# A change to a kernel

A Trainium2 kernel in raw Bass. Each change is traced through the code before it is run; then its result is given, and at the end why.

## The inputs

From the reference program:

~~~python
D_MODEL = 1024
BATCH = 1
SEQ = 512
DEPTH = 1
HEAD_DIM = 64
ROPE_THETA = 10000.0
NORM_EPS = 1e-6
NEG_INF = -1e30
DIFF_HEADS = 4
DIFF_V_DIM = 2 * HEAD_DIM
DIFF_WIDTH = DIFF_HEADS * DIFF_V_DIM
Q_BLOCK = 128
NSA_HEADS = 8
NSA_KV_GROUPS = 2
NSA_HEADS_PER_GROUP = NSA_HEADS // NSA_KV_GROUPS
NSA_WIDTH = NSA_HEADS * HEAD_DIM
KV_COLS = NSA_KV_GROUPS * HEAD_DIM
CMP_BLOCK = 32
CMP_STRIDE = 16
CMP_HIDDEN = 4 * HEAD_DIM
SLC_BLOCK = 64
SLC_TOPK = 16
WINDOW = 512
NSA_Q_BLOCK = 64
N_BRANCHES = 3
MIX_WIDTH = DIFF_WIDTH + NSA_WIDTH
IN_COLS = 2 * DIFF_HEADS * 2 * HEAD_DIM + DIFF_WIDTH + NSA_WIDTH + 6 * KV_COLS + NSA_HEADS * N_BRANCHES
D_FF = ((8 * D_MODEL + 3 * 256 - 1) // (3 * 256)) * 256
DEPTH_2 = 2
N_EVEN = (DEPTH_2 + 1) // 2
N_ODD = DEPTH_2 // 2
D_CONV_A = D_MODEL // 2
N_FOX_HEADS = (D_MODEL // 2) // HEAD_DIM
D_FOX = N_FOX_HEADS * HEAD_DIM
SHORT_CONV_WIDTH = 3
CONFORMER_CONV_WIDTH = 31
BLOCK_Q = 128
_FF_RAW = -(-8 * D_MODEL // 3)
OFF_GB = 0
def setup_inputs(seed=0):
    out = dict(first_inputs(seed))
    for name, value in second_inputs(seed + 1).items():
        if name != "x":
            out[name + "_2"] = value
    return out
def setup_inputs(seed=0):
    import zlib
    import numpy as np
    out = dict(_drawn_inputs(seed))
    spreads = {}
    factors = {'lambda_q2': 8.0,
     'k_cmp_pos': 8.0,
     'b_pw1_2': 5.798,
     'b_dw_2': 3.237,
     'ln_b_2': 6.635,
     'b_pw2_2': 3.814}
    for name, (base, spread) in spreads.items():
        noise = np.random.default_rng([zlib.crc32(name.encode()), seed]).standard_normal(out[name].shape)
        drawn = base * np.exp(spread * noise) if base else spread * noise
        out[name] = jnp.asarray(drawn.astype(out[name].dtype))
    for name, factor in factors.items():
        out[name] = (out[name] * factor).astype(out[name].dtype)
    return out
~~~

## The kernel

This version passes the check below. Parts that the changes do not touch are left out, as marked.

~~~python
import math
from contextlib import ExitStack, contextmanager
import numpy as np
import concourse.bass as bass
from concourse import mybir
P = 128
S = 512
D = 1024
KC = D // P
NB = S // P
HD = 64
F = 2816
FC = F // P
CMP_STRIDE, CMP_LEN = 16, 32
NCMP = (S - CMP_LEN) // CMP_STRIDE + 1
# ... lines 16 to 19 left out
UNIT, DOWN_UNIT = 8, FC // 2
SLOTS, RAW = 4, 4
# ... lines 22 to 32 left out
_A, _B = A_UNITS + KC, len(B_ORDER) + KC
_FFN = 2 * FC + 2 * KC
NORMS_AT = [_A, _A + _FFN, _A + _FFN + _B, _A + 2 * _FFN + _B, _A + 2 * _FFN + _B + 3 * KC, _A + 3 * _FFN + _B + 3 * KC]
# ... lines 36 to 60 left out
class Count:
    def __init__(self):
        self.base, self.reg, self.per = {}, None, {}
    def now(self, name, more=0):
        value = self.base.get(name, 0) + more
        return self.reg * self.per[name] + value if self.reg is not None and name in self.per else value
    def take(self, name, n=1):
        self.base[name] = self.base.get(name, 0) + n
        return self.now(name)
    @contextmanager
    def loop(self, engine, times, **per):
        start = dict(self.base)
        with engine.Fori(0, times) as i:
            self.reg, self.per = i, per
            yield i
        for name, value in self.base.items():
            assert value - start.get(name, 0) == per.get(name, 0), name
            self.base[name] = start.get(name, 0) + times * (value - start.get(name, 0))
        self.reg, self.per = None, {}
# ... lines 80 to 89 left out
def two_blocks(nc, xt, cols_in, tabs_in, angles_in, w8, w11, out, stop):
    ctx = ExitStack()
    with ctx:
        def sb(name, shape, dt=F32, where=None):
            return (where or ctx).enter_context(nc.sbuf_tensor(name, shape, dt))
        def sem(name):
            return ctx.enter_context(nc.semaphore(name))
# ... lines 97 to 99 left out
        ones = sb("ones", [P, P])
# ... lines 101 to 103 left out
        squares = sb("squares", [P, 2, S])
        total = sb("total", [P, S])
        scale_row = sb("scale_row", [P, S])
# ... lines 107 to 109 left out
        tmp = sb("tmp", [P, 2, S])
# ... lines 111 to 120 left out
        h_hi = sb("h_hi", [P, KC, S], F32R, region)
        region.close()
        m_ffn = sb("m_ffn", [P, KC, S])
# ... lines 124 to 129 left out
        m_mix = sb("m_mix", [P, KC, S], F32, region)
# ... lines 131 to 182 left out
        psum = ctx.enter_context(nc.psum_tensor("psum", [P, 8, 512], F32))
        STAT_ROW, STAT_COL = 6, 7
        rot, ident = tabs[:, TAB["rot"]:TAB["rot"] + P], tabs[:, TAB["ident"]:TAB["ident"] + P]
        weights_landed = [sem(f"weights_landed_{j}") for j in range(RAW)]
        x_landed = [sem(f"x_landed_{j}") for j in range(4)]
        cols_landed, tabs_landed, decay_landed, stored = (
# ... lines 189 to 196 stand in the diff
        evacuated, summed, col_scaled, col_ready, row_ready = (
            sem(s) for s in ("evacuated", "summed", "col_scaled", "col_ready", "row_ready"))
        post_scaled, h_low = sem("post_scaled"), sem("h_low")
        set_up, rope_cos, rope_added, angles_scaled, partner_read = (
            sem(s) for s in ("set_up", "rope_cos", "rope_added", "angles_scaled", "partner_read"))
        conv_chunk, glu_low, taps_split = sem("conv_chunk"), sem("glu_low"), sem("taps_split")
        blocks_added, blocks_low, hid_low, cmp_step, cmp_weighed, cmp_done = (
            sem(s) for s in ("blocks_added", "blocks_low", "hid_low", "cmp_step", "cmp_weighed", "cmp_done"))
        maxed, combined, coef_step, turned_dve, row_done, diff_step = (
            sem(s) for s in ("maxed", "combined", "coef_step", "turned_dve", "row_done", "diff_step"))
        hidden, hidden_low, mix_step, forget_step, conv_step, centred, normed = (
            sem(s) for s in ("hidden", "hidden_low", "mix_step", "forget_step", "conv_step", "centred", "normed"))
        glu_high, diag_ready = sem("glu_high"), sem("diag_ready")
        h_high, squared, rooted, lam_exped, gates_ready = (
            sem(s) for s in ("h_high", "squared", "rooted", "lam_exped", "gates_ready"))
        blocks_high, hid_silu, hid_high, cmp_exped, cmp_turned = (
            sem(s) for s in ("blocks_high", "hid_silu", "hid_high", "cmp_exped", "cmp_turned"))
        exped, turned_act, diff_squared, diff_rooted = (
            sem(s) for s in ("exped", "turned_act", "diff_squared", "diff_rooted"))
        silu_ready, hidden_high, forget_act, sigmoid_ready, ln_silu = (
            sem(s) for s in ("silu_ready", "hidden_high", "forget_act", "sigmoid_ready", "ln_silu"))
        def col(name, j=0, n=1):
            return cols[:, bass.ds(j + COL[name], n)]
# ... lines 220 to 255 left out
        def _(sp):
# ... lines 257 to 259 left out
            def load(tiles, source, i, j):
                slot = j % RAW
                if n.base.get("units_split", 0) + 1 > RAW:
                    sp.wait_ge(units_split, n.now("units_split", 1 - RAW))
                n.take("units_split")
                sp.dma_start(raw[:, slot, 0:tiles * P], source[i]).then_inc(weights_landed[slot], 16)
            for tiles, count in SEGMENTS:
# ... lines 267 to 273 left out
                times, rest = divmod(count - peel, SLOTS)
                phase = n.base.get("units_split", 0)
                first = at[tiles] + peel
                with n.loop(sp, times, units_split=SLOTS) as i:
                    for j in range(SLOTS):
                        load(tiles, source, i * SLOTS + (first + j), phase + j)
                for j in range(rest):
                    load(tiles, source, first + times * SLOTS + j, phase + j)
                at[tiles] += count
            if stop == 99:
                for c in range(KC):
                    sp.wait_ge(x_ready, 5 * KC + c + 1)
# ... lines 286 to 288 left out
        def _(pool):
            n = Count()
            def split(tiles, j):
                slot, w = j % SLOTS, tiles * P
                pool.wait_ge(weights_landed[j % RAW], n.take(f"landed_{j % RAW}", 16))
                if n.base.get("units", 0) >= SLOTS:
                    pool.wait_ge(unit_done, n.now("units", 1 - SLOTS))
                pool.sem_inc(unit_taken, 1)
                nc.gpsimd.tensor_scalar(w_hi[:, slot, 0:w], raw[:, j % RAW, 0:w], 1.0, 1.0, ALU.mult, ALU.mult)\
                    .then_inc(high_split, 1)
                pool.wait_ge(high_split, n.take("units"))
# ... lines 300 to 306 stand in the diff
            for tiles, count in SEGMENTS:
                cuts = [at + SLOTS for at in NORMS_AT[:-1] if u < at + SLOTS <= u + count]
                for at in cuts:
                    ends.append((tiles, at, True))
# ... lines 311 to 313 left out
            for tiles, end, norm_after in ends:
                count = end - n.base.get("units", 0)
                peel = SLOTS if n.base.get("units", 0) == 0 else 0
                for j in range(peel):
                    split(tiles, j)
                times, rest = divmod(count - peel, SLOTS)
                phase = n.base.get("units", 0)
                per = {f"landed_{j}": 16 * SLOTS // RAW for j in range(RAW)}
                if times:
                    with n.loop(pool, times, units=SLOTS, **per):
# ... lines 324 to 331 left out
        def _(pe):
# ... lines 333 to 337 left out
            def next_unit():
                slot = n.base.get("units_split", 0) % SLOTS
                pe.wait_ge(units_split, n.take("units_split"))
                return [lambda t, w=w: w[:, slot, t * P:(t + 1) * P] for w in (w_hi, w_lo)]
            def next_bank():
                g = n.base.get("group", 0)
                if g >= 4:
                    pe.wait_ge(evacuated, n.now("group", -3))
                n.take("group")
                return g % 4
            def feature_unit(h, tiles=UNIT, first=True, last=True, bank=None, width=S, k_wait=None):
                w = next_unit()
                for t in range(tiles):
                    if k_wait is not None:
                        pe.wait_ge(h_low, k_wait + t + 1)
                    mm = three(psum[:, bank, 0:width], [w[0](t), w[1](t)], h(t), first and t == 0,
                               last and t == tiles - 1)
# ... lines 355 to 372 stand in the diff
                    mm = pe.matmul(psum[:, STAT_ROW, b * P:(b + 1) * P], scale_col[:, b:b + 1].to_broadcast([P, P]),
                                   ident, start=True, stop=True)
                mm.then_inc(row_spread, 1)
            def first_unit():
                bank = next_bank()
                w = next_unit()
                for t in range(UNIT):
                    pe.wait_ge(h_low, n.take("h_low"))
# ... lines 381 to 388 stand in the diff
                if r >= 2:
                    pe.wait_ge(partner_read, r - 1)
                if partnered_chunk(name) == "rope":
                    mm = pe.matmul(psum[:, 4 + r % 2, :], rot, tmp[:, r % 2, :], start=True, stop=True)
                else:
                    for b in range(NB):
                        mm = pe.transpose(psum[:, 4 + r % 2, b * P:(b + 1) * P], tmp[:, r % 2, b * P:(b + 1) * P], ident)
                mm.then_inc(partnered, 1)
# ... lines 397 to 408 left out
            def w_out():
                start = n.base["h_low"]
                n.take("h_low", KC)
                for u in range(KC):
# ... lines 413 to 418 stand in the diff
                with n.loop(pe, times, units_split=4, group=4):
                    for u in range(4):
                        feature_unit(h_of, bank=next_bank())
                pe.wait_ge(hidden_low, n.take("hidden_low", FC))
                with n.loop(pe, 2, units_split=8, group=4):
                    for c in range(4):
                        bank = next_bank()
                        for half in range(2):
                            feature_unit(lambda t: [g_hi[:, half * DOWN_UNIT + t, :], g_lo[:, half * DOWN_UNIT + t, :]],
# ... lines 428 to 433 stand in the diff
                first_score = np.cumsum([0] + [scores_of(r) for r in rows]).tolist()
                def turned_before(r, what):
                    return sum((row[3] in TURNED_BY_ACT) == (what == "act") for row in rows[:r + 1])
# ... lines 437 to 440 left out
                for t in range(len(rows) + LAG_MIX):
                    if t < len(rows):
                        i = rows[t][3]
                        for m in range(scores_of(rows[t])):
# ... lines 445 to 447 left out
                            pe.matmul(psum[:, s % 4, 0:(i + 1) * P], query(rows[t], m), keys(rows[t], m),
                                      start=True, stop=False)
                            pe.matmul(psum[:, s % 4, i * P:(i + 1) * P], ident16[:], causal16[:],
                                      start=False, stop=True).then_inc(scored, 1)
                    r = t - LAG_TURN
                    if 0 <= r < len(rows):
# ... lines 454 to 459 left out
                        for j in range(rows[r][3] + 1):
                            mm = pe.transpose(psum[:, 4 + r % 2, j * P:(j + 1) * P], e[:, 0, r % 4, j * P:(j + 1) * P],
                                              ident)
                        mm.then_inc(transposed, 1)
                    r = t - LAG_MIX
                    if 0 <= r < len(rows):
# ... lines 466 to 469 left out
                        for j in range(rows[r][3] + 1):
                            mm = pe.matmul(psum[:, 6 + r % 2, 0:width], t_out[:, r % 3, j, :], values(rows[r], j),
# ... lines 472 to 478 left out
            def turn_outputs(o, chunks, done):
                for c in range(chunks):
                    if c >= 4:
                        pe.wait_ge(h_low, done + c - 3)
                    for b in range(NB):
                        mm = pe.transpose(psum[:, 4 + c % 4, b * P:(b + 1) * P], o[:, b, c * P:(c + 1) * P], ident)
                    mm.then_inc(o_turned, 1)
            def compression(name):
# ... lines 487 to 501 left out
                for g in range(2):
                    part = slice(g * NCMP, (g + 1) * NCMP)
                    for m in range(2):
                        mm = three(psum[0:NCMP, bank, HD + g * HD:2 * HD + g * HD],
                                   [hid_hi[:, 2 + m, part], hid_lo[:, 2 + m, part]],
                                   [w[0](2 + m)[:, 0:HD], w[1](2 + m)[:, 0:HD]], m == 0, m == 1)
                mm.then_inc(unit_done, 1)
                return True
            def cmp_attention(j):
                if j == 0:
                    pe.wait_ge(set_up, 2)
                    pe.matmul(psum[:, 3, 0:2], ones[0:HD, :], lam[0:HD, 0:2], start=True, stop=True).then_inc(lam_summed, 1)
# ... lines 514 to 516 left out
                if j < CMP_FROM or i >= NB:
                    return
                if step == 0:
# ... lines 520 to 524 left out
                    for head in range(8):
                        g = head // 4
                        mm = pe.matmul(psum[:, 6 + g, 32 * (head % 4):32 * (head % 4) + NCMP],
                                       nqk[HD * g:HD * g + HD, head % 4, i * P:(i + 1) * P],
                                       k_cmp[HD * g:HD * g + HD, g * NCMP:(g + 1) * NCMP], start=True, stop=True)
                    mm.then_inc(cmp_scored, 1)
                elif step == 1:
                    pe.wait_ge(cmp_weighed, i + 1)
                    for g in range(2):
                        mm = pe.transpose(psum[:, 6, g * P:(g + 1) * P], e_ring[:, 0, i, g * P:(g + 1) * P], ident)
                    mm.then_inc(cmp_transposed, 1)
                else:
                    pe.wait_ge(cmp_turned, i + 1)
                    for g in range(2):
# ... lines 539 to 544 stand in the diff
            if stop == 2:
                return
            attention(diff_rows() + nsa_rows(), e_ring, t_ring)
            pe.wait_ge(row_done, n.now("rows"))
# ... lines 549 to 553 left out
            swiglu()
# ... lines 555 to 559 left out
            pe.wait_ge(row_done, n.now("rows"))
# ... lines 561 to 564 left out
            swiglu()
            if stop == 6:
                return
            def conv(j):
                pe.wait_ge(glu_low, j + 1)
                for k in range(TAPS):
                    pe.wait_ge(diag_ready, 2 * (j * TAPS + k + 1))
                    three(psum[:, 4 + j, :], [diag_hi[:, k, :], diag_lo[:, k, :]],
                          [glu_hi[:, j, k:k + S], glu_lo[:, j, k:k + S]], k == 0, k == TAPS - 1)\
                        .then_inc(tap_used, 1)
# ... lines 575 to 579 left out
            for c in range(KC):
                pe.wait_ge(conv_chunk, c + 1)
                add_columns(y_dw[:, CONV_ORDER[c], :], c == 0, c == KC - 1)
            row_stat()
            for c in range(KC):
                pe.wait_ge(squared, n.take("squared"))
                add_columns(squares[:, c % 2, :], c == 0, c == KC - 1)
# ... lines 587 to 590 left out
            swiglu()
        @block.scalar
        def _(act):
            n = Count()
            def copy(out_ap, in_ap, **kw):
                return nc.scalar.activation(out_ap, in_ap, ACT.Copy, **kw)
            def square(j, source, of_x):
                if j >= 2 and of_x:
                    act.wait_ge(column_added, n.base.get("column_added", 0) + j - 1)
                elif j >= 2:
# ... lines 601 to 639 stand in the diff
                    n.take("evacuated")
                    act.wait_ge(hidden, n.take("hidden"))
                    copy(g_hi[:, f, :], squares[:, 1, :]).then_inc(hidden_high, 1)
                chunk(0)
                chunk(1)
# ... lines 645 to 651 stand in the diff
                for t in range(len(rows) + LAG_TURN + 1):
                    if t < len(rows):
                        i = rows[t][3]
                        if t >= 4:
                            act.wait_ge(transposed, base["rows"] + t - 3)
                        for m in range(scores_of(rows[t])):
                            s = first_score[t] + m
                            act.wait_ge(maxed, base["scored"] + s + 1)
                            nc.scalar.activation(e[:, m, t % 4, 0:(i + 1) * P], psum[:, s % 4, 0:(i + 1) * P], ACT.Exp,
                                                 bias=maxima[:, s:s + 1], accum_out=sums[:, s:s + 1]).then_inc(exped, 1)
                    r = t - LAG_TURN
                    if 0 <= r < len(rows) and rows[r][3] in TURNED_BY_ACT:
# ... lines 664 to 667 left out
                        copy(t_out[:, r % 3, 0:rows[r][3] + 1, :].rearrange("p b q -> p (b q)"), psum[:, 4 + r % 2, 0:w])\
# ... lines 669 to 672 left out
            def turn_outputs(chunks, scale, first):
                for c in range(chunks):
                    act.wait_ge(o_turned, n.take("o_turned"))
                    kw = dict(scale=subln_s[:, 0:1]) if scale and c < 4 else {}
                    copy(h_hi[:, first + c, :], psum[:, 4 + c % 4, :], **kw).then_inc(h_high, 1)
            for j in range(4):
                act.dma_start(x[:, 2 * j:2 * j + 2, :], xt[:, 2 * j:2 * j + 2, :]).then_inc(x_landed[j], 16)
# ... lines 680 to 689 stand in the diff
            nc.scalar.activation(lam[:, 2:4], psum[:, 3, 0:2], ACT.Exp).then_inc(lam_exped, 1)
            for kind in range(2):
                act.wait_ge(blocks_added, 8 * (kind + 1))
                copy(blocks_hi[:, kind, :, :], blocks[:, kind, :, :]).then_inc(blocks_high, 1)
# ... lines 694 to 698 left out
            copy(hid_hi[:], hid_s[:]).then_inc(hid_high, 1)
            for i in range(NB):
# ... lines 701 to 703 left out
                copy(t_ring[:, 0, 2 * (i % 2):2 * (i % 2) + 2, :].rearrange("p b q -> p (b q)"), psum[:, 6, 0:256])\
# ... lines 705 to 708 left out
            def diff_norm(t):
                if t == 24:
                    act.wait_ge(row_done, 16)
                    nc.scalar.activation(m_ffn[:, 0:4, :], o_all[:, :, 0:4 * P], ACT.Square).then_inc(diff_squared, 1)
                if t == 30:
                    act.wait_ge(diff_step, 3)
# ... lines 715 to 725 stand in the diff
            act.wait_ge(forget_step, 4)
            nc.scalar.activation(forget[:, 3, :], forget[:, 2, :], ACT.Exp, scale=-1.0).then_inc(forget_act, 1)
            act.wait_ge(forget_act, 1)
            nc.scalar.activation(forget[:, 4, :], forget[:, 3, :], ACT.Ln, bias=1.0).then_inc(forget_act, 1)
# ... lines 730 to 733 left out
            for c in range(4):
                act.wait_ge(mix_step, 5 * (c + 1))
                if c == 0:
                    act.wait_ge(unit_done, NORMS_AT[1] + len(B_ORDER))
# ... lines 738 to 748 stand in the diff
            def gate(c):
                act.wait_ge(evacuated, n.take("evacuated"))
                nc.scalar.activation(squares[:, 0, :], tmp[:, 0, :], ACT.Sigmoid, bias=col("b_pw1", c + KC)).then_inc(sigmoid_ready, 1)
                n.take("evacuated")
            def diagonals(j, first, last):
                for k in range(first, last):
                    if j:
                        act.wait_ge(tap_used, k + 1)
                    copy(diag_hi[:, k, :], ident, scale=col("w_dw", CONV_PE[j] * TAPS + k)).then_inc(diag_ready, 1)
                    copy(diag_lo[:, k, :], ident, scale=taps_lo[:, j * TAPS + k:j * TAPS + k + 1]).then_inc(diag_ready, 1)
            act.wait_ge(taps_split, 2)
            for c, share in enumerate((10, 20, 26, TAPS)):
                gate(c)
                if c in CONV_PE:
                    act.wait_ge(conv_step, 1 + 2 * TAPS + c - 1)
                    copy(glu_hi[:, c - 2, :], glu[:, c, :]).then_inc(glu_high, 1)
# ... lines 765 to 771 left out
            for c in range(KC):
                act.wait_ge(centred, c + 1)
                if c >= 2:
                    act.wait_ge(column_added, n.base["column_added"] + KC + c - 1)
                nc.scalar.activation(squares[:, c % 2, :], y_dw[:, c, :], ACT.Square).then_inc(squared, 1)
            n.take("column_added", 2 * KC)
            roots()
            for c in range(KC):
                act.wait_ge(normed, c + 1)
                if c >= 2:
                    act.wait_ge(h_low, 6 * KC + c - 1)
                nc.scalar.activation(squares[:, c % 2, :], tmp[:, c % 2, :], ACT.Silu, scale=col("ln_g", c),
                                     bias=col("ln_b", c)).then_inc(ln_silu, 1)
# ... lines 785 to 795 stand in the diff
            n = Count()
            v = nc.vector
            def clear_total():
                v.memset(total[:], 0.0).then_inc(summed, 1)
                n.take("summed")
            def add_square(c):
                dve.wait_ge(squared, n.take("squared"))
                dve.wait_ge(summed, n.now("summed"))
                v.tensor_tensor(total[:], total[:], squares[:, c, :], ALU.add).then_inc(summed, 1)
                n.take("summed")
# ... lines 806 to 818 stand in the diff
                dve.wait_ge(row_ready, n.take("row_ready"))
            def low_part(c, pre):
                dve.wait_ge(h_high, n.take("h_high"))
                v.scalar_tensor_tensor(h_lo[:, c, :], x[:, c, :], col(pre, c), h_hi[:, c, :].bitcast(F32),
                                       ALU.mult, ALU.subtract).then_inc(h_low, 1)
                n.take("h_low")
            def norm(m, post, pre):
                for c in range(KC + 1):
# ... lines 827 to 834 stand in the diff
                if pre:
                    stat(EPS_RMS, True)
            def group(u=1):
                bank = n.base.get("evacuated", 0) % 4
# ... lines 839 to 860 stand in the diff
                    v.tensor_tensor(tmp[:, 0, :], group(), scale_row[:], ALU.mult).then_inc(evacuated, 1)
                    v.tensor_tensor(tmp[:, 1, :], group(), scale_row[:], ALU.mult).then_inc(evacuated, 1)
                    dve.wait_ge(silu_ready, n.take("silu_ready"))
                    dve.wait_ge(evacuated, n.now("evacuated"))
                    v.tensor_tensor(squares[:, 1, :], squares[:, 0, :], tmp[:, 1, :], ALU.mult).then_inc(hidden, 1)
                    dve.wait_ge(hidden_high, n.take("hidden_high"))
                    v.tensor_tensor(g_lo[:, f, :], squares[:, 1, :], g_hi[:, f, :].bitcast(F32), ALU.subtract)\
                        .then_inc(hidden_low, 1)
                chunk(0)
                chunk(1)
# ... lines 871 to 877 stand in the diff
                for t in range(len(rows) + LAG_MIX + 1):
                    if t < len(rows):
                        for m in range(scores_of(rows[t])):
                            s = first_score[t] + m
                            dve.wait_ge(scored, base["scored"] + s + 1)
                            v.tensor_reduce(maxima[:, s:s + 1], psum[:, s % 4, 0:(rows[t][3] + 1) * P], AX, ALU.max, negate=True)\
                                .then_inc(maxed, 1)
                    r = t - 2
                    if 0 <= r < len(rows) and rows[r][0] == "diff":
# ... lines 887 to 894 left out
                        v.scalar_tensor_tensor(e[:, 0, r % 4, 0:w], e[:, 1, r % 4, 0:w], coef[:, s:s + 1], e[:, 0, r % 4, 0:w],
                                               ALU.mult, ALU.add).then_inc(combined, 1)
# ... lines 897 to 905 left out
                    if 0 <= r < len(rows):
# ... lines 907 to 911 left out
                        place = mixed_place(rows[r])
# ... lines 913 to 956 left out
            def partner(name, at):
                r = n.base.get("partners", 0)
                ropes = n.base.get("ropes", 0)
                if partnered_chunk(name) == "rope":
                    scale = HD ** -0.5 if name[1] == "q" else 1.0
# ... lines 962 to 975 left out
                else:
                    dve.wait_ge(partnered, r + 1)
                    c = int(name[-1]) if name[-1].isdigit() else 0
                    place = {"dv": v_diff[:, :, c * P:(c + 1) * P], "vs": v_nsa[:, 0, :, :], "vw": v_nsa[:, 1, :, :],
# ... lines 980 to 983 left out
            def split_blocks(kind):
# ... lines 985 to 987 left out
                for g in range(2):
                    half = slice(g * HD, (g + 1) * HD)
                    tokens = nqk[half, 4 + kind, :].rearrange("p (n s) -> p n s", s=CMP_STRIDE)
                    for parity in range(2):
                        for a in range(2):
                            place = blocks[parity * HD:(parity + 1) * HD, kind, 8 * a:8 * a + 8, g * NCMP:(g + 1) * NCMP]
# ... lines 994 to 1032 left out
            for j, name in enumerate(A_ORDER):
# ... lines 1034 to 1061 left out
                if j >= CMP_FROM and i < NB and step == 2:
                    dve.wait_ge(cmp_mixed, i + 1)
                    v.tensor_copy(o_all[:, i, 4 * P:D], psum[:, 7, :]).then_inc(cmp_done, 1)
            partner(A_ORDER[-1], len(A_ORDER) - 1)
            dve.wait_ge(cmp_done, NB)
            if stop == 2:
                return
            def diff_norm(t):
                o = o_all[:, :, 0:4 * P].rearrange("p b (h e) -> p b h e", h=4)
                sixteen = [diff_ms[:, j, :].rearrange("p (b h) -> p b h", b=NB) for j in range(4)]
                if t == 26:
                    dve.wait_ge(diff_squared, 1)
                    v.tensor_reduce(diff_ms[:, 0, :], m_ffn[:, 0:4, :].rearrange("p b (h e) -> p (b h) e", h=4), AX, ALU.add)\
                        .then_inc(diff_step, 1)
                if t == 27:
                    dve.wait_ge(diff_step, 1)
                    v.tensor_scalar(diff_ms[:, 3, :], diff_ms[:, 0, :], 1.0 / P, EPS_RMS, ALU.mult, ALU.add).then_inc(diff_step, 1)
                    dve.wait_ge(diff_step, 2)
                    v.tensor_copy(diff_ms[:, 1, :], diff_ms[:, 3, :]).then_inc(diff_step, 1)
                if t == 31:
# ... lines 1082 to 1084 left out
                    dve.wait_ge(row_done, 16)
                    for b in range(NB):
                        part = o_all[:, b, 0:4 * P].rearrange("p (h e) -> p h e", h=4)
                        ins = v.tensor_tensor(part, part, diff_ms[:, 3, 4 * b:4 * b + 4].unsqueeze(2).to_broadcast([P, 4, P]), ALU.mult)
# ... lines 1089 to 1095 stand in the diff
            swiglu(m_ffn)
            norm(m_ffn, "ffn_post", "mix_pre_0")
            if stop == 4:
                return
            for j, name in enumerate(B_ORDER):
                which, c = name.rstrip("0123"), int(name[-1]) if name != "f" else 0
                bank = group()
                if which == "f":
                    v.tensor_tensor(forget[:, 0, :], bank[0:8, :], scale_row[0:8, :], ALU.mult).then_inc(evacuated, 1)
                    dve.wait_ge(evacuated, n.now("evacuated"))
                    v.tensor_scalar(forget[:, 1, :], forget[:, 0, :], cols[0:8, COL["b_forget"]:COL["b_forget"] + 1], None, ALU.add)\
# ... lines 1107 to 1115 left out
                    v.tensor_tensor_scan(forget[:, 3, :], ones[0:8, 0:1].to_broadcast([8, S]), forget[:, 1, :], 0.0,
                                         ALU.mult, ALU.add).then_inc(forget_step, 1)
                    v.memset(padded[:, 0:2], 0.0)
                    n.take("set")
                elif which == "v":
                    dve.wait_ge(mix_step, n.now("mix_step"))
                    v.tensor_tensor(tmp[:, n.now("raws") % 2, :], bank, scale_row[:], ALU.mult).then_inc(evacuated, 1)
                    n.take("raws")
                elif which in ("gc", "xa"):
                    if c:
                        dve.wait_ge(mix_step, n.now("mix_step"))
                    v.tensor_tensor(tmp[:, int(which == "xa"), :], bank, scale_row[:], ALU.mult).then_inc(evacuated, 1)
                elif which == "gb":
                    dve.wait_ge(evacuated, n.now("evacuated", -1))
                    v.tensor_tensor(padded[:, 2:S + 2], tmp[:, 0, :], tmp[:, 1, :], ALU.mult).then_inc(mix_step, 1)
                    dve.wait_ge(mix_step, n.take("mix_step"))
                    v.tensor_tensor(tmp[:, 0, :], bank, scale_row[:], ALU.mult).then_inc(evacuated, 1)
                    w = [col("w_short", 3 * c + k) for k in range(3)]
                    v.tensor_scalar(squares[:, 0, :], padded[:, 0:S], w[0], None, ALU.mult).then_inc(mix_step, 1)
# ... lines 1135 to 1138 left out
                    v.scalar_tensor_tensor(squares[:, 0, :], padded[:, 2:S + 2], w[2], squares[:, 1, :], ALU.mult, ALU.add)\
                        .then_inc(mix_step, 1)
                    dve.wait_ge(mix_step, n.take("mix_step"))
                    dve.wait_ge(evacuated, n.now("evacuated"))
                    v.tensor_tensor(y_conv[:, c, :], squares[:, 0, :], tmp[:, 0, :], ALU.mult).then_inc(mix_step, 1)
                    n.take("mix_step")
                elif which in ("q", "k"):
# ... lines 1146 to 1148 left out
                    place = q_fox if which == "q" else k_fox
                    scale = HD ** -0.5 if which == "q" else 1.0
                    for half in range(2):
                        part = slice(half * HD, (half + 1) * HD)
                        ins = v.scalar_tensor_tensor(place[0:HD, 2 * c + half, :], bank[part, :], scale, scale_row[part, :],
# ... lines 1154 to 1156 left out
                    partner(B_ORDER[j - 1], j - 1)
            for c in range(4):
                dve.wait_ge(h_high, n.take("h_high"))
                v.tensor_tensor(h_lo[:, c, :], y_conv[:, c, :], h_hi[:, c, :].bitcast(F32), ALU.subtract).then_inc(h_low, 1)
# ... lines 1161 to 1167 stand in the diff
            swiglu(m_ffn)
            norm(m_ffn, "ffn_post_0", "mix_pre_1")
            if stop == 6:
                return
# ... lines 1172 to 1177 left out
            def conformer_chunk(c, on_pe=False):
                v.tensor_tensor(tmp[:, 0, :], group(), scale_row[:], ALU.mult).then_inc(evacuated, 1)
                v.tensor_tensor(tmp[:, 1, :], group(), scale_row[:], ALU.mult).then_inc(evacuated, 1)
                dve.wait_ge(sigmoid_ready, n.take("sigmoid_ready"))
                dve.wait_ge(evacuated, n.now("evacuated"))
                v.scalar_tensor_tensor(glu[:, c, TAPS - 1:TAPS - 1 + S], tmp[:, 1, :], col("b_pw1", c), squares[:, 0, :], ALU.add, ALU.mult)\
# ... lines 1184 to 1191 left out
                for k in range(1, TAPS):
                    dve.wait_ge(conv_step, n.take("conv_step"))
                    v.scalar_tensor_tensor(y_dw[:, c, :], glu[:, c, k:k + S], col("w_dw", c * TAPS + k), y_dw[:, c, :],
                                           ALU.mult, ALU.add).then_inc(conv_chunk if k == TAPS - 1 else conv_step, 1)
# ... lines 1196 to 1199 left out
            with n.loop(dve, 2, unit_done=4, evacuated=4, sigmoid_ready=2, conv_step=2 * TAPS) as i:
                conformer_chunk(i * 2 + 4)
                conformer_chunk(i * 2 + 5)
            for j, c in enumerate(CONV_PE):
                dve.wait_ge(tap_used, (j + 1) * TAPS)
                v.tensor_scalar(y_dw[:, c, :], psum[:, 4 + j, :], col("b_dw", c), None, ALU.add).then_inc(conv_chunk, 1)
            dve.wait_ge(column_added, n.take("column_added", KC))
            v.tensor_scalar(scale_col[:], psum[:, STAT_COL, 0:NB], 1.0 / D, None, ALU.mult).then_inc(col_ready, 1)
            row()
            dve.wait_ge(conv_chunk, KC)
            for c in range(KC):
                v.tensor_tensor(y_dw[:, c, :], y_dw[:, c, :], scale_row[:], ALU.subtract).then_inc(centred, 1)
            stat(EPS_LN, True)
            for c in range(KC + 1):
                if c < KC:
                    if c >= 2:
                        dve.wait_ge(ln_silu, c - 1)
                    v.tensor_tensor(tmp[:, c % 2, :], y_dw[:, c, :], scale_row[:], ALU.mult).then_inc(normed, 1)
                if c:
                    dve.wait_ge(h_high, n.take("h_high"))
# ... lines 1220 to 1226 stand in the diff
            swiglu(m_ffn)
            norm(m_ffn, "ffn_post_1", None)
def shape_tables():
    inv = (1.0 / (np.float32(10000.0) ** (np.arange(0, HD, 2, dtype=np.float32) / np.float32(HD)))).astype(np.float32)
# ... lines 1231 to 1239 left out
    token = np.arange(S).reshape(NB, P).T
    end = np.arange(32) * CMP_STRIDE + CMP_LEN - 1
    seen = (end[None, None, :] <= token[:, :, None]) & (np.arange(32) < NCMP)
    t[:, TAB["cmp_mask"]:TAB["cmp_mask"] + NB * 32] = np.where(seen, 0.0, NEG).reshape(P, NB * 32)
# ... lines 1244 to 1251 left out
def lay_out(a):
# ... lines 1253 to 1273 left out
    def swiglu(gate, up, w_down):
        for f in range(FC):
            wide.extend([tiles_of(gate, all8, f), tiles_of(up, all8, f)])
        for c in range(KC):
            down.extend([tiles_of(w_down, slice(DOWN_UNIT * h, DOWN_UNIT * (h + 1)), c) for h in range(2)])
# ... lines 1279 to 1328 left out
~~~

## The check

Each version is built for the chip and then run in the instruction-level simulator with its race detector on. The run must end, and the outputs must be finite and agree with the reference within bounds. A version can fail by a data race, a semaphore race, a deadlock, NaN or inf, wrong values, a read of memory that it has not written, or a refusal by the build. The simulator fills memory that was never written with NaN and refuses most reads of bytes that still belong to an earlier tile. The race detector takes semaphore waits and drains, with what follows from them, as order. Queue order serves between TensorE's matmuls and transposes, except in the row-tile case below; on another engine it does not order a compute instruction's write after an earlier compute instruction's read, whatever the distance. It also counts as data races, when nothing orders them, two engines on one PSUM bank and 32-partition quadrant, reads included; two matmuls from different row tiles of one tiling mode into one bank and quadrant; and two Pool instructions in which different Q7 cores both read or both write the same 16 partitions, the cores being counted from each operand's start partition. A wait on an engine's compute instruction covers its earlier compute instructions. Most reads of SBUF or PSUM bytes last written under another tensor's name are refused, padding included.

## Change 1, to the kernel above

~~~diff
--- before.py
+++ after.py
@@ -189,8 +189,8 @@
             sem(s) for s in ("cols_landed", "tabs_landed", "decay_landed", "stored"))
         unit_taken, high_split, units_split = sem("unit_taken"), sem("high_split"), sem("units_split")
         x_ready = sem("x_ready")
-        unit_done, col_summed, column_added, row_spread, partnered, conv_done, tap_used = (
-            sem(s) for s in ("unit_done", "col_summed", "column_added", "row_spread", "partnered", "conv_done", "tap_used"))
+        unit_done, column_added, row_spread, partnered, conv_done, tap_used = (
+            sem(s) for s in ("unit_done", "column_added", "row_spread", "partnered", "conv_done", "tap_used"))
         lam_summed, cmp_scored, cmp_transposed, cmp_mixed = (
             sem(s) for s in ("lam_summed", "cmp_scored", "cmp_transposed", "cmp_mixed"))
         scored, transposed, mixed, o_turned = (sem(s) for s in ("scored", "transposed", "mixed", "o_turned"))
@@ -300,7 +300,8 @@
                 nc.gpsimd.tensor_tensor(w_lo[:, slot, 0:w], raw[:, j % RAW, 0:w], w_hi[:, slot, 0:w].bitcast(F32),
                                         ALU.subtract).then_inc(units_split, 1)
             def add_norm():
-                for c in range(KC):
+                n.take("post_scaled")
+                for c in range(1, KC):
                     pool.wait_ge(post_scaled, n.take("post_scaled"))
                     nc.gpsimd.tensor_tensor(x[:, c, :], x[:, c, :], tmp[:, c % 2, :], ALU.add).then_inc(x_ready, 1)
             ends, u = [], 0
@@ -355,18 +356,23 @@
                 mm.then_inc(unit_done, 1)
             def h_of(t):
                 return [h_hi[:, t, :], h_lo[:, t, :]]
+            def stay_warm(times):
+                for _ in range(times):
+                    pe.matmul(psum[:, 5, :].rearrange("p (b t) -> p b t", b=NB), ones[:],
+                              ones[:].unsqueeze(1).to_broadcast([P, NB, P]), start=True, stop=True)
             def col_stat():
-                pe.wait_ge(summed, n.take("summed", KC + 1))
-                n.take("squared", KC)
-                for b in range(NB):
-                    mm = pe.matmul(psum[:, STAT_COL, b:b + 1], total[:, b * P:(b + 1) * P], ones[:, 0:1],
-                                   start=True, stop=True)
-                mm.then_inc(col_summed, 1)
+                stay_warm(1)
+                pe.wait_ge(summed, n.take("summed", KC))
+                add_columns(total, True, False)
+                pe.wait_ge(squared, n.take("squared", KC))
+                add_columns(squares[:, (KC - 1) % 2, :], False, True)
+                stay_warm(1)
             def add_columns(source, b_first, last):
                 for b in range(NB):
                     mm = pe.matmul(psum[:, STAT_COL, b:b + 1], source[:, b * P:(b + 1) * P], ones[:, 0:1],
                                    start=b_first and b == 0, stop=last and b == NB - 1, skip_group_check=True)
                 mm.then_inc(column_added, 1)
+                n.take("column_added")
             def row_stat():
                 pe.wait_ge(col_ready, n.take("col_ready"))
                 for b in range(NB):
@@ -381,8 +387,11 @@
                     mm = three(psum[:, bank, :], [w[0](t), w[1](t)], h_of(t), t == 0, t == UNIT - 1)
                     if t == UNIT - 1:
                         mm.then_inc(unit_done, 1)
-                    pe.wait_ge(squared, n.take("squared"))
-                    add_columns(squares[:, t % 2, :], t == 0, t == UNIT - 1)
+                    if t:
+                        pe.wait_ge(squared, n.take("squared"))
+                        add_columns(squares[:, (t - 1) % 2, :], t == 1, False)
+                pe.wait_ge(squared, n.take("squared"))
+                add_columns(squares[:, (UNIT - 1) % 2, :], False, True)
             def partner(name, behind=1):
                 r = n.base.get("partners", 0)
                 pe.wait_ge(evacuated, n.now("group", -behind))
@@ -413,6 +422,7 @@
                     feature_unit(h_of, bank=next_bank(), k_wait=start if u == 0 else None)
                 col_stat()
                 row_stat()
+                stay_warm(3)
             def swiglu():
                 project("-" * 4)
                 times = (2 * FC - 4) // 4
@@ -428,6 +438,7 @@
                                          DOWN_UNIT, half == 0, half == 1, bank)
                 col_stat()
                 row_stat()
+                stay_warm(3)
             def attention(rows, e, t_out):
                 base = {k: n.base.get(k, 0) for k in ("scored", "rows", "combined", "turned_act", "turned_dve")}
                 pe.wait_ge(evacuated, n.now("group"))
@@ -539,6 +550,8 @@
                         mm = pe.matmul(psum[:, 7, g * 4 * HD:(g + 1) * 4 * HD], t_ring[:, 0, 2 * (i % 2) + g, :],
                                        v_cmp[:, g, :], start=True, stop=True)
                     mm.then_inc(cmp_mixed, 1)
+            pe.wait_ge(set_up, 1)
+            stay_warm(7)
             project(A_ORDER, compression, cmp_attention)
             partner(A_ORDER[-1], 0)
             pe.wait_ge(cmp_done, NB)
@@ -601,39 +614,35 @@
                     act.wait_ge(summed, n.base.get("summed", 0) + j)
                 nc.scalar.activation(squares[:, j % 2, :], source, ACT.Square).then_inc(squared, 1)
             def stat_done(of_x):
-                n.take("column_added" if of_x else "summed", KC if of_x else KC + 1)
+                n.take("column_added", KC if of_x else 2)
+                n.take("summed", 0 if of_x else KC)
             def load_sqrt():
                 nc.scalar.activation(spare[:], ones[:, 0:1], ACT.Sqrt)
             def roots():
                 act.wait_ge(col_scaled, n.take("col_scaled"))
                 nc.scalar.activation(root[:], variance[:], ACT.Sqrt).then_inc(rooted, 1)
             def norm(pre):
-                for c in range(KC):
-                    act.wait_ge(x_ready, n.take("x_ready"))
-                    copy(h_hi[:, c, :], x[:, c, :], scale=col(pre, c)).then_inc(h_high, 1)
-                    square(c, x[:, c, :], True)
+                for c in range(KC + 1):
+                    if c < KC:
+                        act.wait_ge(x_ready, n.take("x_ready"))
+                        copy(h_hi[:, c, :], x[:, c, :], scale=col(pre, c)).then_inc(h_high, 1)
+                    if c:
+                        square(c - 1, x[:, c - 1, :], True)
                 stat_done(True)
                 roots()
-            def outputs(m, loops):
+            def outputs(m, k, bias=None):
                 load_sqrt()
-                if not loops:
-                    for c in range(KC):
-                        act.wait_ge(evacuated, n.take("evacuated"))
-                        square(c, m[:, c, :], False)
-                else:
-                    start = n.base["summed"]
-                    for c in range(2):
-                        act.wait_ge(evacuated, n.take("evacuated"))
-                        square(c, m[:, c, :], False)
-                    n.base["sq"] = start
-                    with n.loop(act, 3, evacuated=2, sq=2) as i:
-                        for c in range(2):
-                            act.wait_ge(evacuated, n.take("evacuated"))
-                            act.wait_ge(summed, n.take("sq") + 1)
-                            nc.scalar.activation(squares[:, c, :], m[:, i * 2 + (2 + c), :], ACT.Square).then_inc(squared, 1)
+                for c in range(KC - 1):
+                    act.wait_ge(evacuated, n.take("evacuated"))
+                    square(c, m[:, c, :], False)
+                act.wait_ge(unit_done, NORMS_AT[k])
+                act.wait_ge(summed, n.base.get("summed", 0) + KC - 1)
+                kw = dict(bias=col(bias, KC - 1)) if bias else {}
+                nc.scalar.activation(squares[:, (KC - 1) % 2, :], psum[:, 3, :], ACT.Square, **kw).then_inc(squared, 1)
+                n.take("evacuated")
                 stat_done(False)
                 roots()
-            def swiglu(m):
+            def swiglu(m, k):
                 def chunk(f):
                     act.wait_ge(evacuated, n.take("evacuated"))
                     nc.scalar.activation(squares[:, 0, :], tmp[:, 0, :], ACT.Silu).then_inc(silu_ready, 1)
@@ -645,7 +654,7 @@
                 with n.loop(act, FC // 2 - 1, evacuated=4, hidden=2) as i:
                     chunk(i * 2 + 2)
                     chunk(i * 2 + 3)
-                outputs(m, True)
+                outputs(m, k)
             def attention(rows, e, t_out, maxima, sums, extra=lambda t: None):
                 base = {k: n.base.get(k, 0) for k in ("scored", "rows")}
                 first_score = np.cumsum([0] + [scores_of(r) for r in rows]).tolist()
@@ -680,10 +689,12 @@
             act.wait_ge(set_up, 1)
             load_sqrt()
             act.wait_ge(cols_landed, 16)
-            for c in range(KC):
-                act.wait_ge(x_landed[c // 2], 16)
-                copy(h_hi[:, c, :], x[:, c, :], scale=col("attn_pre", c)).then_inc(h_high, 1)
-                square(c, x[:, c, :], True)
+            for c in range(KC + 1):
+                if c < KC:
+                    act.wait_ge(x_landed[c // 2], 16)
+                    copy(h_hi[:, c, :], x[:, c, :], scale=col("attn_pre", c)).then_inc(h_high, 1)
+                if c:
+                    square(c - 1, x[:, c - 1, :], True)
             stat_done(True)
             roots()
             act.wait_ge(lam_summed, 1)
@@ -715,11 +726,11 @@
                     nc.scalar.activation(diff_ms[:, 2, :], diff_ms[:, 1, :], ACT.Sqrt).then_inc(diff_rooted, 1)
             attention(diff_rows() + nsa_rows(), e_ring, t_ring, neg_max, row_sum, diff_norm)
             turn_outputs(KC, True, 0)
-            outputs(m_mix, False)
+            outputs(m_mix, 0)
             if stop == 3:
                 return
             norm("ffn_pre")
-            swiglu(m_ffn)
+            swiglu(m_ffn, 1)
             if stop == 4:
                 return
             norm("mix_pre_0")
@@ -738,11 +749,11 @@
                 copy(h_hi[:, c, :], y_conv[:, c, :]).then_inc(h_high, 1)
             attention(fox_rows(), e_ring_b, t_ring_b, neg_max_b, row_sum_b)
             turn_outputs(4, False, 4)
-            outputs(m_mix, False)
+            outputs(m_mix, 2)
             if stop == 5:
                 return
             norm("ffn_pre_0")
-            swiglu(m_ffn)
+            swiglu(m_ffn, 3)
             if stop == 6:
                 return
             norm("mix_pre_1")
@@ -785,11 +796,11 @@
                 act.wait_ge(ln_silu, c + 1)
                 copy(h_hi[:, c, :], squares[:, c % 2, :]).then_inc(h_high, 1)
             act.wait_ge(h_low, 7 * KC)
-            outputs(m_mix, False)
+            outputs(m_mix, 4, "b_pw2")
             if stop == 7:
                 return
             norm("ffn_pre_1")
-            swiglu(m_ffn)
+            swiglu(m_ffn, 5)
             act.wait_ge(x_ready, 1)
         @block.vector
         def _(dve):
@@ -806,13 +817,14 @@
             def stat(eps, of_x=False):
                 if of_x:
                     n.take("squared", KC)
-                    dve.wait_ge(column_added, n.take("column_added", KC))
-                else:
-                    dve.wait_ge(col_summed, n.take("col_summed"))
+                dve.wait_ge(column_added, n.take("column_added", KC if of_x else 2))
                 v.tensor_scalar(variance[:], psum[:, STAT_COL, 0:NB], 1.0 / D, eps, ALU.mult, ALU.add).then_inc(col_scaled, 1)
                 dve.wait_ge(rooted, n.take("rooted"))
                 v.reciprocal(scale_col[:], root[:]).then_inc(col_ready, 1)
-                row()
+                if of_x:
+                    row()
+                else:
+                    dve.wait_ge(row_spread, n.take("row_spread"))
             def row():
                 dve.wait_ge(row_spread, n.take("row_spread"))
                 v.tensor_copy(scale_row[:], psum[:, STAT_ROW, :]).then_inc(row_ready, 1)
@@ -827,8 +839,12 @@
                     if c < KC:
                         if c >= 2:
                             dve.wait_ge(x_ready, n.base.get("x_ready", 0) + c - 1)
-                        v.scalar_tensor_tensor(tmp[:, c % 2, :], m[:, c, :], col(post, c), scale_row[:], ALU.mult, ALU.mult)\
-                            .then_inc(post_scaled, 1)
+                        v.scalar_tensor_tensor(tmp[:, c % 2, :], m[:, c, :], col(post, c), psum[:, STAT_ROW, :],
+                                               ALU.mult, ALU.mult).then_inc(post_scaled, 1)
+                        n.take("post_scaled")
+                        if c == 0:
+                            dve.wait_ge(post_scaled, n.now("post_scaled"))
+                            v.tensor_tensor(x[:, 0, :], x[:, 0, :], tmp[:, 0, :], ALU.add).then_inc(x_ready, 1)
                     if c and pre:
                         low_part(c - 1, pre)
                 n.take("x_ready", KC)
@@ -839,22 +855,17 @@
                 dve.wait_ge(unit_done, n.take("unit_done", u))
                 n.take("evacuated")
                 return psum[:, bank, :]
-            def outputs(m, times, units, bias=None):
+            def outputs(m, units, bias=None):
                 clear_total()
-                def one(c, place):
+                for c in range(KC):
                     source = group(units)
                     if bias:
                         v.tensor_scalar(m[:, c, :], source, col(bias, c), None, ALU.add).then_inc(evacuated, 1)
                     else:
                         v.tensor_copy(m[:, c, :], source).then_inc(evacuated, 1)
-                    add_square(place)
-                if times == 1:
-                    for c in range(KC):
-                        one(c, c % 2)
-                else:
-                    with n.loop(dve, times, unit_done=4 * units, evacuated=4, squared=4, summed=4) as i:
-                        for c in range(4):
-                            one(i * 4 + c, c % 2)
+                    if c < KC - 1:
+                        add_square(c % 2)
+                n.take("squared")
                 stat(EPS_RMS)
             def swiglu(m):
                 def chunk(f):
@@ -871,7 +882,7 @@
                 with n.loop(dve, FC // 2 - 1, unit_done=4, evacuated=4, silu_ready=2, hidden_high=2) as i:
                     chunk(i * 2 + 2)
                     chunk(i * 2 + 3)
-                outputs(m, 2, 2)
+                outputs(m, 2)
             def attention(rows, e, t_out, maxima, sums, inverse, extra=lambda t: None):
                 base = {k: n.base.get(k, 0) for k in ("scored", "rows")}
                 first_score = np.cumsum([0] + [scores_of(r) for r in rows]).tolist()
@@ -1089,7 +1100,7 @@
                     ins.then_inc(diff_step, 1)
             attention(diff_rows() + nsa_rows(), e_ring, t_ring, neg_max, row_sum, inv_sum, diff_norm)
             turn_outputs(KC, True, 0)
-            outputs(m_mix, 1, 1)
+            outputs(m_mix, 1)
             norm(m_mix, "attn_post", "ffn_pre")
             if stop == 3:
                 return
@@ -1161,7 +1172,7 @@
                 n.take("h_low")
             attention(fox_rows(), e_ring_b, t_ring_b, neg_max_b, row_sum_b, inv_sum_b)
             turn_outputs(4, False, 4)
-            outputs(m_mix, 1, 1)
+            outputs(m_mix, 1)
             norm(m_mix, "mix_post_0", "ffn_pre_0")
             if stop == 5:
                 return
@@ -1220,7 +1231,7 @@
                     v.tensor_tensor(h_lo[:, c - 1, :], squares[:, (c - 1) % 2, :], h_hi[:, c - 1, :].bitcast(F32), ALU.subtract)\
                         .then_inc(h_low, 1)
                     n.take("h_low")
-            outputs(m_mix, 1, 1, "b_pw2")
+            outputs(m_mix, 1, "b_pw2")
             norm(m_mix, "mix_post_1", "ffn_pre_1")
             if stop == 7:
                 return
~~~

### Trace

**Step 1. Hunks in order.**
- Semaphores: `col_summed` goes.
- Pool `add_norm`: takes one `post_scaled`, and its loop starts at c=1 over `x`, `tmp`, `x_ready`.
- PE: `stay_warm` writes PSUM bank 5 from `ones`. `col_stat` becomes two `add_columns` groups on bank 7, from `total` and `squares`. `add_columns` takes `column_added`.
- PE `first_unit`: column sums trail by one chunk.
- PE `w_out` and `swiglu`: `stay_warm(3)`. Before the first projection: wait on `set_up`, then `stay_warm(7)`.
- ACT `stat_done`: new counts. `norm` and the initial norm: the square trails the copy. `outputs`: seven squares from `m`, the eighth from `psum[:, 3, :]`. Callers pass k and a bias name.
- DVE `stat`: waits on `column_added`; `row()` is skipped for outputs. `norm` reads `psum[:, STAT_ROW, :]` and adds x chunk 0 itself. `outputs` is unrolled with seven adds. Callers change.

**Step 2. Counts around x chunk 0.** Pool's skipped `n.take("post_scaled")` makes its first wait base+2. DVE scales c=0 (post_scaled base+1), waits for it, and adds into `x[:, 0, :]` with x_ready base+1. It then scales c=1 (base+2). Can Pool's increment for c=1 meet the wait for x_ready base+1? Pool waits for the c=1 scaling, a later DVE instruction than the add, and such a wait covers earlier DVE instructions. The two increments are ordered.

For c=2, DVE rewrites `tmp[:, 0, :]` after x_ready base+1, so its own add has finished reading. For c=3, base+2 is Pool's c=1. For c=7, base+6 is Pool's c=5. SP's first store wait, `5 * KC + c + 1` = 41, is met by the DVE add of chunk 0 in the sixth norm.

**Step 3. Earlier reads of `x[:, 0, :]`.** ACT's copy and square of the previous norm precede `rooted`, on which DVE waited. DVE's own `low_part(0)` feeds h_low, which PE waits on before the unit_done that DVE later takes. The new write has an order behind both.

**Step 4. Trailing squares.** ACT issues copy0, copy1, square0, copy2, square1, copy3, square2. Square2 waits for column_added base+1. PE gives that at t=1, needing h_low 2 and squared 1, both behind instructions already issued. A middle trip: square4 needs column_added 3, given at t=3 with h_low 4 and squared 3. The last: square7 needs 6, given at t=6. PE takes seven squares in the loop and one after it, eight in all. No cycle arises, and each slot is rewritten only after its column sum.

**Step 5. `col_stat`.** `clear_total` gives summed +1 and c=0..6 give +7, so PE's `take("summed", KC)` = 8 matches. The first matmul starts bank 7 and clears its bits. Columns 1 to 3 then overwrite, and the second group, without start, accumulates. This agrees with what the Trainium skill's PSUM page says of `first_mm` and its zero region. Two `column_added` increments match the 2 taken by ACT and DVE. Squared is 8 on PE, ACT and DVE (seven taken in `add_square`, one bare).

**Step 6. Bank 5 and bank 6.** Are bank 5's readers finished when `stay_warm` writes? Output turning reads it through ACT copies. PE has waited on h_low for every chunk by the end of the first output unit, and h_low follows h_high. Convolution bank 5 is read by DVE before `conv_chunk`, on which PE waits. For the initial seven, `set_up` 1 is the value ACT also awaits before reading `ones`; the writing line is left out. The matmul has 128 stationary and 512 moving columns, one full bank, which is legal.

Bank 6 is now read by DVE through the post-norm. PE next writes it in `row_stat`, after a `col_ready` that DVE issues behind those reads. At the final norm nothing follows. A PSUM operand beside one SBUF tensor is a legal DVE form.

**Step 7. The eighth square.** Which accesses touch the last output's bank? DVE `outputs` at c=7:
`source = group(units)`, then `v.tensor_copy(m[:, c, :], source).then_inc(evacuated, 1)`.
ACT, after c=6:
`act.wait_ge(unit_done, NORMS_AT[k])`
`act.wait_ge(summed, n.base.get("summed", 0) + KC - 1)`
`nc.scalar.activation(..., psum[:, 3, :], ACT.Square, **kw)`
followed by a bare `n.take("evacuated")`, with no wait.

By hand, from zero bases and a bank count that is a multiple of four: c=0 is bank 0, c=3 bank 3, c=4 bank 0, c=7 bank 3. ACT has waited evacuated 7, which covers only c=6. The summed wait is 7: the clear plus the adds of c=0..5. Unit_done comes from PE. None of these follows DVE's c=7 copy.

Does the reverse order hold? DVE's add for c=6 waits squared 7, which is ACT's square of c=6. Its c=7 copy then waits only for unit_done. Nothing on DVE awaits squared 8, since `if c < KC - 1` drops the last `add_square`. PE awaits squared 8 only in `col_stat`, and DVE meets that later through column_added, after its copy.

So after square 6 and the last unit, ACT's square and DVE's copy both read bank 3 on all four quadrants, with no order either way. Two reads suffice: the PSUM page says read against read on one bank and quadrant raises a collision and returns wrong data. The check counts it as a data race.

**Step 8. Is bank 3 always right?** The bank is `n.base.get("evacuated", 0) % 4`. The printed B branches handle gc, gb, xa, q, k and v, apparently four each, plus f. That suggests 25 groups; the order list is left out. A SwiGLU adds 44+8 = 52 and the mixer outputs 8, both multiples of four. If B has 25, output sets before and after B end in different banks, so a fixed 3 would miss on one side and give wrong values there. The omitted lines cannot settle this. Where the bank is 3, step 7 applies.

**Step 9. Remaining places.** `scale_row` is not refreshed for outputs, yet its only reader there now takes bank 6. `row_ready` is counted only in `row()`. The bias on the last square matches the DVE bias for `b_pw2`.

**Step 10. Weighing.** The unordered ACT and DVE reads of bank 3 come first and recur in each output set that ends there. The constant bank is a possible second fault, of wrong values. No deadlock was found. The forecast is a data race by PSUM bank conflict.

Verdict before the run: it fails with a data race (chance of passing: 6 in 100).

### Result

The version failed with a data race.

~~~text
PsumBankConflict: PSUM bank conflict (core 0): Activation READ(psum) and the earlier DVE READ(psum) both use PSUM bank 3, partitions 0-31, and nothing orders them: the earlier instruction is DVE instruction #606 and engine Activation is only synchronized with DVE instructions through #604.
Prior Instruction I-10236 : DVE TensorCopy wait:S[unit_done]>=40 out=[dt.float32@m_mix_set+3584:[[4096, 128], [1, 512]]] in=[dt.float32@psum_set+1536:[[4096, 128], [1, 512]]]  update:S[evacuated]++1
Current Instruction I-8094 : ACT Activation wait:S[summed]>=7 out=[dt.float32@squares_set+512:[[1024, 128], [1, 512]]] in=[dt.float32@psum_set+1536:[[4096, 128], [1, 512]], 0, 1, 0] func=ActivationFunctionType.Square  update:S[squared]++1
~~~

## Trying a fix

Step 7 found it: DVE #606 is the c=7 copy behind unit_done>=40; ACT's square waits summed>=7, reaching only #604. ACT needs evacuated's eighth count before reading. Step 8's likely bank slip sits in the same activation, so its bank comes from the count too.

~~~diff
--- before.py
+++ after.py
@@ -639,6 +639,7 @@
                 act.wait_ge(summed, n.base.get("summed", 0) + KC - 1)
                 kw = dict(bias=col(bias, KC - 1)) if bias else {}
-                nc.scalar.activation(squares[:, (KC - 1) % 2, :], psum[:, 3, :], ACT.Square, **kw).then_inc(squared, 1)
-                n.take("evacuated")
+                bank = n.base["evacuated"] % 4
+                act.wait_ge(evacuated, n.take("evacuated"))
+                nc.scalar.activation(squares[:, (KC - 1) % 2, :], psum[:, bank, :], ACT.Square, **kw).then_inc(squared, 1)
                 stat_done(False)
                 roots()
~~~

The eighth square now follows DVE's c=7 copy, which needs only unit_done, so no cycle arises. PE awaits the eighth squared in col_stat before any later group, so the bank is not overwritten under ACT. Taking the bank from evacuated before its take matches DVE's group(), also if B has 25 groups. The remaining risks are ACT's counts in left-out lines and a second fault hidden behind the first, perhaps around bank 5 or bank 6. Chance of passing: 85 in 100.

The patched version passed the check.

The run confirms that waiting for the eighth `evacuated` closes the race, and that the counted bank gives right values; nothing ran on a chip. It is a cure: ACT still squares from PSUM but can no longer go ahead of DVE's copy. "ACT needs evacuated's eighth count" is too strong, since an order either way serves. "ACT's square waits summed>=7, reaching only #604" credits the wrong wait: `summed` 7 reaches only the add of c=5, and the earlier wait for the seventh `evacuated` is what reaches the c=6 copy, by the code's order #604. The "likely bank slip" was a guess at left-out lines; no run shows that a fixed 3 was wrong.

## Why change 1 failed

The deciding rule is in the check and on the Trainium skill's PSUM page: two engines may not use one bank and 32-partition quadrant unordered, even to read. Before the change ACT squared `m[:, c, :]` after `evacuated`, so it did not touch this bank.

A chip can be harmed. The PSUM page measured overlapping ScalarE and VectorE reads of one bank and quadrant: error 1004 and mostly wrong data. How often these two reads would overlap is not run.

The trace in hindsight. Step 7 decided it.

Step 8 rested on left-out lines and a guess of 25 groups in B. The runs neither bear out nor rule out its doubt, "a fixed 3 would miss on one side": the one output set that the message shows ends in bank 3, and the patched version takes the bank from the count, so it passes whether or not the fixed 3 was right. Step 6 leaned on an unprinted `set_up` line. The pass also bears out, for the checker, the column sums, the warm-up matmuls and DVE's own add of chunk 0.

To carry over. When a change lets a second engine access a PSUM bank, list both engines' accesses to that bank and find what orders each pair that shares a 32-partition quadrant, reads included. A bookkeeping `take` without `wait_ge` orders nothing.
